# A change to a kernel

A Trainium2 kernel in Tile for eight cores. Each change is traced through the code before it is run; then its result is given, and at the end why.

## The inputs

From the reference program:

~~~python
D_MODEL = 1024
BATCH = 1
SEQ = 1024
DEPTH = 1
CHUNK = 64
Q_BLOCK = 128
HEAD_DIM_RWKV = 64
RWKV_DIM = D_MODEL // 2
RWKV_HEADS = RWKV_DIM // HEAD_DIM_RWKV
DECAY_LORA = 64
ICLR_LORA = 64
GATE_LORA = 160
GN_EPS = 64e-5
MLA_HEADS = D_MODEL // 128
Q_LORA = 384
KV_LORA = 256
QK_NOPE = 64
QK_ROPE = 32
V_HEAD = 64
QK_HEAD = QK_NOPE + QK_ROPE
ROPE_THETA = 10000.0
D_FF = 2752
LN_EPS = 1e-5
RMS_EPS = 1e-6
ALPHA = (2.0 * DEPTH) ** 0.25
BETA = (8.0 * DEPTH) ** -0.25
SHIFT_COLS = 3 * RWKV_DIM + DECAY_LORA + ICLR_LORA + GATE_LORA
MLA_COLS = Q_LORA + KV_LORA + QK_ROPE
IN_COLS = SHIFT_COLS + MLA_COLS + 2 * D_MODEL
kernel_name = "hybrid_rwkv7_mla_macaron_deepnorm"
_first_inputs = setup_float32
~~~

The reference program's inputs, by name, type and shape, before any split over the cores:

~~~text
x: bfloat16 [1, 1024, 1024]
ffn1_w1: bfloat16 [1, 1024, 2752]
ffn1_w3: bfloat16 [1, 1024, 2752]
ffn1_w2: bfloat16 [1, 2752, 1024]
ln1_g: bfloat16 [1, 1024]
ln1_b: bfloat16 [1, 1024]
w_in: bfloat16 [1, 1024, 4544]
mu_shift: bfloat16 [1, 1824]
w0: bfloat16 [1, 512]
w_decay_up: bfloat16 [1, 64, 512]
a0: bfloat16 [1, 512]
w_iclr_up: bfloat16 [1, 64, 512]
w_gate_up: bfloat16 [1, 160, 512]
k_k: bfloat16 [1, 512]
k_a: bfloat16 [1, 512]
r_k: bfloat16 [1, 8, 64]
gn_g: bfloat16 [1, 512]
gn_b: bfloat16 [1, 512]
q_norm_g: bfloat16 [1, 384]
w_q_up: bfloat16 [1, 384, 768]
kv_norm_g: bfloat16 [1, 256]
w_kv_up: bfloat16 [1, 256, 1024]
w_up_rwkv: bfloat16 [1, 512, 1024]
w_up_mla: bfloat16 [1, 512, 1024]
w_o: bfloat16 [1, 1024, 1024]
ln2_g: bfloat16 [1, 1024]
ln2_b: bfloat16 [1, 1024]
ffn2_w1: bfloat16 [1, 1024, 2752]
ffn2_w3: bfloat16 [1, 1024, 2752]
ffn2_w2: bfloat16 [1, 2752, 1024]
ln3_g: bfloat16 [1, 1024]
ln3_b: bfloat16 [1, 1024]
~~~

## The kernel

This version passes the check below. Parts that the changes do not touch are left out, as marked.

~~~python
import numpy as np
import ml_dtypes
import concourse.bass as bass
from concourse import mybir
from concourse.replica_groups import get_hbm_peer
from concourse.libnrt import PhysicalAddress, logical_to_physical_core_id, get_dma_mask_from_physical
BF = mybir.dt.bfloat16
F32 = mybir.dt.float32
AF = mybir.ActivationFunctionType
OP = mybir.AluOpType
AX = mybir.AxisListType
POOL = mybir.EngineType.Pool
G8 = [list(range(8))]
D = 1024
FF = 2752
FH = FF // 2
ALPHA = 2.0 ** 0.25
SHIFT = 1824
MLA0 = 1824
GATE0 = 2496
EM05 = float(np.exp(-0.5))
SCALE = 96.0 ** -0.5
WBUFS = 9
def input_shard_spec():
    return {
        "x": (None, ("core_a", "core_b"), None),
        "ffn1_w1": (None, None, "hbm"),
        "ffn1_w3": (None, None, "hbm"),
        "ffn1_w2": (None, "hbm", None),
    }
def _consts():
    n = 128
    i = np.arange(n)[:, None]
    j = np.arange(n)[None, :]
    cols = {}
    parts = []
    def put(name, a):
        a = np.asarray(a, np.float32)
        cols[name] = (sum(p.shape[1] for p in parts), a.shape[1])
        parts.append(a)
    put("bones", (i // 64 == j // 64))
    put("cen", np.eye(n) - (i // 64 == j // 64) / 64.0)
# ... lines 43 to 63 left out
def _core_table():
    inv = 10000.0 ** (-np.arange(0, 32, 2, dtype=np.float32) / 32)
    ang = np.arange(1024, dtype=np.float32)[:, None] * inv[None, :].astype(np.float32)
    t = np.zeros((8, 128, 40), np.float32)
    t[:, :, 0:16] = np.cos(ang).reshape(8, 128, 16)
    t[:, :, 16:32] = np.sin(ang).reshape(8, 128, 16)
    for c in range(1, 8):
        t[c, :, 32 + c - 1] = 1.0
    return t
def kernel(tc, ins, outs):
    nc = tc.nc
    V, S, T, P = nc.vector, nc.scalar, nc.tensor, nc.gpsimd
    cst_np, ccol = _consts()
    cst_d = nc.inline_tensor(cst_np, name="cst_tab")
    id_d = nc.inline_tensor(np.eye(128).astype(ml_dtypes.bfloat16), name="id_tab")
    ind_d = nc.inline_tensor((np.arange(512)[None, :] // 128 == np.arange(4)[:, None]).astype(ml_dtypes.bfloat16), name="ind_tab")
    core_d = nc.inline_tensor(_core_table(), name="core_tab")
    pid = nc.sync.partition_id()
    pid_p = nc.gpsimd.partition_id()
    par_ = pid % 2
    I = {k: (ins[k][0] if ins[k].shape[0] == 1 else ins[k]) for k in ins}
# ... lines 85 to 89 left out
    ):
        def slot():
            return wp.tile([128, 4096], BF, name="wchunk", tag="w")
        gate = [None, 0]
        loads = []
        def after(a, b, kind):
            tc.add_manual_dep(a.ins, b.ins.name, mybir.DependencyInfo(kind, mybir.DependencyReason.DATA), reason="order")
        def pin(a, b):
            after(a, b, mybir.DependencyClass.NoSync)
        def dma(out, in_):
            d = nc.sync.dma_start(out=out, in_=in_)
            if gate[0] is not None:
                after(d, gate[0], mybir.DependencyClass.Sync)
                gate[0] = None
            if gate[1]:
                if len(loads) >= gate[1]:
                    after(d, loads[-gate[1]], mybir.DependencyClass.Sync)
                loads.append(d)
        def load(t, o, src, nk, ncol):
            v = t[:, o:o + nk * ncol].rearrange("p (k f) -> p k f", k=nk)
            dma(v, src)
            return v
        def chunk(src, nk, ncol):
            return load(slot(), 0, src, nk, ncol)
        def psum(dt=F32, n=512):
            return pp.tile([128, n], dt, name="psA", tag="a", bufs=3)
        def psm(dt=F32, n=512):
            return pp.tile([128, n], dt, name="psM", tag="m", bufs=2)
        def pst_(dt=F32, n=512):
            return pp.tile([128, n], dt, name="psT", tag="t", bufs=2)
        def psg(dt=F32, n=512):
            return pp.tile([128, n], dt, name="psG", tag="g", bufs=1)
        def flat(t):
            return t[:].rearrange("p j t -> p (j t)")
        xo = sb.tile([128, D], BF, name="xo", tag="q0")
        xp = sb.tile([128, D], BF, name="xp", tag="q1")
        ident_t = sb.tile([128, 128], BF, name="ident_t")
# ... lines 127 to 133 left out
        for c in range(2):
            t = slot()
            a = load(t, 0, w1[:, :, c * 256:(c + 1) * 256], 8, 256)
            b = load(t, 2048, w3[:, :, c * 256:(c + 1) * 256], 8, 256)
            f1.append((a, b, 256))
        for c0, c1 in ((512, 1024), (1024, FH)):
            f1.append((chunk(w1[:, :, c0:c1], 8, c1 - c0), chunk(w3[:, :, c0:c1], 8, c1 - c0), c1 - c0))
        cst = sb.tile([128, cst_np.shape[1]], BF, name="cst")
        nc.sync.dma_start(out=cst[:], in_=cst_d[:, :])
        def C(name):
            a, w = ccol[name]
            return cst[:, a:a + w]
        prow = sb.tile([64, 128], BF, name="prow")
        V.memset(prow[:], 0.0)
        mu = I["mu_shift"]
        P.dma_start(out=prow[0:14, :], in_=mu[0:1792].rearrange("(r f) -> r f", f=128))
        P.dma_start(out=prow[14:15, 0:32], in_=mu[1792:1824].rearrange("(r f) -> r f", r=1))
# ... lines 151 to 160 left out
        brow = sb.tile([4, 2, 128], BF, name="brow", tag="r2")
        ind4 = sb.tile([4, 512], BF, name="ind4", tag="W")
        P.dma_start(out=ind4[:], in_=ind_d[:, :])
        P.dma_start(out=brow[:, 0, :], in_=I["w0"].rearrange("(r f) -> r f", r=4))
        P.dma_start(out=brow[:, 1, :], in_=I["a0"].rearrange("(r f) -> r f", r=4))
        ctab = sb.tile([128, 40], F32, name="ctab")
        P.dma_start(out=ctab[:], in_=core_d[bass.ds(pid_p, 1), :, :].rearrange("o p f -> (o p) f"))
        w2c = []
        for c in range(2):
            w2c.append(chunk(I["ffn1_w2"][c * 512:(c + 1) * 512, :].rearrange("(j p) d -> p j d", p=128), 4, D))
        t = slot()
        load(t, 0, I["ffn1_w2"][1024:1280, :].rearrange("(j p) d -> p j d", p=128), 2, D)
        nc.sync.dma_start(out=t[0:96, 2 * D:3 * D], in_=I["ffn1_w2"][1280:FH, :])
        w2c.append(t[:].rearrange("p (k f) -> p k f", k=4))
        lnp = {}
        def load_ln(n):
            for s in ("g", "b"):
                t = sb.tile([128, D], BF, name="lnp_" + s)
                dma(t[:], I["%s_%s" % (n, s)].partition_broadcast(128))
                lnp[n + s] = t
        load_ln("ln1")
        win = I["w_in"].rearrange("(k p) f -> p k f", p=128)
        wA = chunk(win[:, :, MLA0:MLA0 + 512], 8, 512)
        s2 = slot()
        wB = load(s2, 0, win[:, :, MLA0 + 512:MLA0 + 672], 8, 160)
        wqu = load(s2, 1280, I["w_q_up"].rearrange("(k p) f -> p k f", p=128), 3, 768)
        wrkv = {}
        wrkv["k"] = chunk(win[:, :, 512:1024], 8, 512)
        def rsqrt(out, in_, w, eps):
            t = wk.tile([128, 8], F32, name="rs_t")
            V.tensor_scalar(t[:, 0:w], in_, 1.0, eps, OP.mult, OP.add)
            P.tensor_tensor(out, t[:, 0:w], nh1[:].to_broadcast([128, w]), OP.pow)
        epsg = sb.tile([128, 1], F32, name="epsg")
        P.memset(epsg[:], 64e-5)
        c8l2 = sb.tile([128, 1], F32, name="c8l2")
        P.memset(c8l2[:], 8.0 * float(np.log(2.0)))
        eps6 = sb.tile([128, 1], F32, name="eps6")
        P.memset(eps6[:], 1e-6)
        nh1 = sb.tile([128, 1], F32, name="nh1")
        P.memset(nh1[:], -0.5)
        def layer_norm(u, n, eps, out, fill):
            st = wk.tile([128, 2, 6], F32, name="ln_st")
# ... lines 203 to 205 left out
            ag = wk.tile([128, 2], F32, name="ln_ag")
            V.bn_aggr(ag[:], st[:].rearrange("p a b -> p (a b)"))
            rs = wk.tile([128, 1], F32, name="ln_rs")
# ... lines 209 to 217 left out
            def full(o):
                for c in range(3):
                    V.scalar_tensor_tensor(o[:, sls[c]], u[:, sls[c]], rs[:], b[:, sls[c]], OP.mult, OP.add)
                P.tensor_tensor(o[:, sls[3]], u[:, sls[3]], b[:, sls[3]], OP.add)
            return full
        def keep_warm(n, first):
            p = psg()
            for _ in range(n):
                m = T.matmul(p[:], lhsT=C("zero"), rhs=cst[:, 0:512], start=True, stop=True)
                if first is not None:
                    pin(m, first)
        xT = sb.tile([128, 8, 256], BF, name="xT", tag="t4")
# ... lines 230 to 234 left out
        hT = sb.tile([128, 11, 256], BF, name="ffn1_hT", tag="t7")
        j0 = 0
        for a, b, nco in f1:
            for c0 in range(0, nco, 256):
# ... lines 239 to 247 left out
                si = wk.tile([128, 512], F32, name="ffn_si", tag="si", bufs=3)
# ... lines 249 to 252 left out
        def ffn1_out(t0, last=True):
            po = [psm(), psm()] if last else [psum(), psum()]
            for j in range(11):
                m = 96 if j == 10 else 128
                for h in range(2):
                    T.matmul(po[h][:], lhsT=hT[0:m, j, t0:t0 + 128], rhs=w2c[j // 4][0:m, j % 4, h * 512:(h + 1) * 512],
                             start=(j == 0), stop=(last and j == 10))
            return po
        pq = ffn1_out(128)
        pbf = sb.tile([128, D], BF, name="pbf", tag="q2")
        S.copy(pbf[:, 0:512], pq[0][:])
        V.tensor_copy(pbf[:, 512:1024], pq[1][:])
        prx = sb.tile([128, D], BF, name="prx", tag="q3")
# ... lines 266 to 269 left out
                cc.remote_dma(prx[:], pbf[:], remote_sem=cc.sems[0], pid=peer.peer_pid,
                              routing_id=peer.peer_routing_id, dma_engine_mask=peer.peer_dma_mask)
            cc.wait_inc(cc.sems[0], 16, acquire=[prx[:]])
        prm = sb.tile([128, 64], F32, name="prm")
        pst = psum(BF, 1024)
        T.transpose(pst[:, 0:64], prow[:], ident[0:64, 0:64])
        V.tensor_copy(prm[:], pst[:, 0:64])
        def pv(name, i):
            r, n = prm_rows[name]
            return prm[:, r + i:r + i + 1]
        omu = sb.tile([128, 15], F32, name="omu")
        V.tensor_scalar(omu[:], prm[:, 0:15], -1.0, 1.0, OP.mult, OP.add)
        der = sb.tile([128, 8], F32, name="der")
        ka0 = prm_rows["k_a"][0]
        V.tensor_scalar(der[:, 0:4], prm[:, ka0:ka0 + 4], 0.5, None, OP.mult)
        V.tensor_scalar(der[:, 4:8], prm[:, ka0:ka0 + 4], -0.5, 1.0, OP.mult, OP.add)
        rmask = sb.tile([128, 4, 128], BF, name="rmask", tag="tk")
        P.memset(rmask[:], 1.0)
        P.memset(rmask[:, :, 0:1], 0.0)
        for h in range(2):
            T.matmul(po[h][:], lhsT=ident, rhs=prx[:, h * 512:(h + 1) * 512], start=False, stop=True)
        u = sb.tile([128, D], F32, name="u")
        u_first = []
        def fill1(c, sl):
            u_first.append(V.scalar_tensor_tensor(u[:, sl], po[c][:], 0.5 / ALPHA, xo[:, sl], OP.mult, OP.add))
        h1 = sb.tile([128, D], F32, name="h1")
        h1b = sb.tile([128, D], BF, name="h1b")
        h1l = sb.tile([128, D], BF, name="h1l", tag="m0")
        hT1 = sb.tile([128, 8, 129], BF, name="hT1")
        hi = sb.tile([128, 8, 128], BF, name="hi")
        lT1 = sb.tile([128, 8, 128], BF, name="lT1", tag="m1")
        ln1_full = layer_norm(u, "ln1", 1e-5 / ALPHA ** 2, h1b, fill1)
        gate[0] = u_first[0]
        s1 = slot()
        wC = load(s1, 0, win[:, :, 1536:1824], 8, 288)
        wdec, wicl = s1[:, 2304:2816], s1[:, 2816:3328]
        dma(wdec[0:64, :], I["w_decay_up"])
        dma(wicl[64:128, :], I["w_iclr_up"])
        P.memset(wdec[64:128, :], 0.0)
        P.memset(wicl[0:64, :], 0.0)
        wrkv["v"] = chunk(win[:, :, 1024:1536], 8, 512)
        keep_warm(18, None)
        pth = [psm(BF, 512), psm(BF, 512)]
        ptl = psum(BF, 1024)
        for c in (0, 1, 2, 3, 4, 5, 6, 7):
            o = (c % 4) * 128
            T.transpose(pth[c // 4][:, o:o + 128], h1b[:, c * 128:(c + 1) * 128], ident)
        V.tensor_copy(hi[:, 0:4, :], pth[0][:].rearrange("p (k t) -> p k t", k=4))
        S.copy(hi[:, 4:8, :], pth[1][:].rearrange("p (k t) -> p k t", k=4))
        halo = sb.tile([128, 8], BF, name="halo")
        V.tensor_copy(halo[:], hi[:, :, 127])
        V.tensor_copy(hT1[:, :, 1:129], hi[:])
        ln1_full(h1)
        for c in (0, 3, 1, 2):
            sl = slice(c * 256, (c + 1) * 256)
            (P if c == 3 else V).tensor_tensor(h1l[:, sl], h1[:, sl], h1b[:, sl], OP.subtract)
        for c in range(8):
            T.transpose(ptl[:, c * 128:(c + 1) * 128], h1l[:, c * 128:(c + 1) * 128], ident)
        lT1_i = S.copy(flat(lT1), ptl[:])
        halos = sb.tile([128, 8, 8], BF, name="halos")
        with tc.collective(replica_groups=G8, shared_outs=[halos[:]], sems=1, stream="halo") as cc:
            (recv,) = cc.sems
            cc.remote_dma_broadcast_einops(halos[:], halo[:], remote_sem=recv, repeat="R p f -> S p R f")
            cc.wait_inc(recv, 16, acquire=[halos[:]])
        hsel = sb.tile([128, 8, 8], F32, name="hsel")
        V.tensor_tensor(hsel[:], halos[:], ctab[:, 32:40].unsqueeze(2).to_broadcast([128, 8, 8]), OP.mult)
        hs1 = sb.tile([128, 8], F32, name="hs1")
        V.tensor_reduce(hs1[:], hsel[:].rearrange("p r k -> p k r"), AX.X, OP.add)
        have_halo = V.tensor_copy(hT1[:, :, 0], hs1[:])
        gate[:] = [have_halo, 1]
        wrkv["r"] = chunk(win[:, :, 0:512], 8, 512)
        s3 = slot()
        wkvu = load(s3, 0, I["w_kv_up"].rearrange("(k p) f -> p k f", p=128), 2, D)
        wgu = s3[:, 2048:3072].rearrange("p (k f) -> p k f", k=2)
        P.memset(wgu[32:64, 1, :], 0.0)
        P.memset(wgu[64:128, 1, :], 0.0)
        dma(wgu[:, 0, :], I["w_gate_up"][0:128, :])
        dma(wgu[0:32, 1, :], I["w_gate_up"][128:160, :])
        wG = [chunk(win[:, :, GATE0 + 512 * q:GATE0 + 512 * (q + 1)], 8, 512) for q in range(4)]
        wum = chunk(I["w_up_mla"].rearrange("(k p) f -> p k f", p=128), 4, D)
        wur = chunk(I["w_up_rwkv"].rearrange("(k p) f -> p k f", p=128), 4, D)
        wo = [chunk(I["w_o"][c * 512:(c + 1) * 512, :].rearrange("(k p) f -> p k f", p=128), 4, D) for c in range(2)]
        load_ln("ln2")
        def proj(w, c0, m, dst):
            for k in range(8):
                T.matmul(dst, lhsT=w[:, k, c0:c0 + m], rhs=hT1[:, k, :], start=(k == 0), stop=(k == 7))
        def shift_a(src, m, mrow):
            t = wk.tile([128, 128], F32, name="sh_t", bufs=4)
            S.activation(t[0:m, :], src[:, 1:129], AF.Identity, scale=omu[0:m, mrow:mrow + 1])
            return t
        def shift(dst, src, m, mrow):
            t = shift_a(src, m, mrow)
            V.scalar_tensor_tensor(dst, src[:, 0:128], prm[0:m, mrow:mrow + 1], t[0:m, :], OP.mult, OP.add)
        def ft(name, dt=F32):
            if name in ("gT", "bg", "RB", "eN"):
                return sb.tile([128, 4, 128], dt, name=name)
            if dt is BF:
                return sb.tile([128, 4, 128], dt, name="b_" + name, tag="b1", bufs=11)
            return sb.tile([128, 4, 128], dt, name="f_" + name, tag="f2", bufs=4)
        def bc(name):
            r, n = prm_rows[name]
            return prm[:, r:r + n].unsqueeze(2).to_broadcast([128, n, 128])
        def proj2(n, jj):
            pr = psm()
            for j in range(2):
                proj(wrkv[n], (2 * jj + j) * 128, 128, pr[:, j * 129:(j + 1) * 129])
            return pr
        def shift2(t, pr, jj, row):
            ts = [shift_a(pr[:, j * 129:(j + 1) * 129], 128, row + 2 * jj + j) for j in range(2)]
            for j in range(2):
                V.scalar_tensor_tensor(t[:, 2 * jj + j, :], pr[:, j * 129:j * 129 + 128],
                                       prm[:, row + 2 * jj + j:row + 2 * jj + j + 1], ts[j][:], OP.mult, OP.add)
        def merge(main, *sides):
            for _ in main:
                for side, n in sides:
                    for _ in range(n):
                        next(side, 0)
        def drain(g):
            for _ in g:
                pass
        idb = ident.unsqueeze(1).to_broadcast([128, 4, 128])
        elb = None
        E = mybir.EngineType
        msg = sb.tile([128, 8, 192], BF, name="msg")
        lo = sb.tile([128, 3, 128], F32, name="lo")
        lob = sb.tile([128, 3, 128], BF, name="lob")
        sg = sb.tile([128, 2, 128], BF, name="sg")
        eL = sb.tile([128, 4, 129], F32, name="eL")
        Cz = sb.tile([128, 4, 2, 128], BF, name="Cz")
        Rz = sb.tile([128, 4, 2, 128], BF, name="Rz")
        P.memset(lob[:, 2, :], 0.0)
        P.memset(eL[:, :, 0:1], 1.0)
        for z in (Cz, Rz):
            P.memset(z[0:64, :, 1], 0.0)
            P.memset(z[64:128, :, 0], 0.0)
        P.memset(msg[:], 0.0)
        with tc.manual_schedule(engines={E.PE, E.DVE, E.Activation, E.Pool}):
            latf = sb.tile([128, 5, 128], BF, name="lath", tag="g0")
            latl = sb.tile([128, 5, 128], BF, name="latl", tag="g1")
            lsq = sb.tile([128, 5, 128], BF, name="lsq", tag="g2")
            plA, plB = pst_(), pst_()
            pl = [plA[:, j * 128:(j + 1) * 128] for j in range(4)] + [plB[:, 0:128]]
            def lat(s, src, js):
                for j in js:
                    w, c = (wA, j * 128) if j < 4 else (wB, 0)
                    for k in range(8):
                        T.matmul(pl[j], lhsT=w[:, k, c:c + 128], rhs=src[:, k, :], start=False, stop=False, skip_group_check=True)
                if 4 in js:
                    for k in range(8):
                        T.matmul(plB[:, 128:160], lhsT=src[:, k, :], rhs=wB[:, k, 128:160], start=False, stop=False,
                                 skip_group_check=True)
            T.matmul(plA[:], lhsT=C("zero"), rhs=cst[:, 0:512], start=True, stop=False)
            T.matmul(plB[:], lhsT=C("zero"), rhs=cst[:, 0:512], start=True, stop=False)
            lat(0, hi, (0, 1, 2, 3, 4))
            pw, pa_ = psum(), psum()
            for p, b in ((pw, 0), (pa_, 1)):
                T.matmul(p[:], lhsT=brow[:, b, :], rhs=ind4[:], start=True, stop=False)
            pc = psum()
            proj(wC, 0, 128, pc[:, 0:129])
            shift(lo[:, 0, :], pc[:, 0:129], 128, 12)
            S.activation(lob[0:64, 0, :], lo[0:64, 0, :], AF.Tanh)
            V.tensor_copy(lob[64:128, 0, :], lo[64:128, 0, :])
            kf = ft("p_k", BF)
            pk0 = proj2("k", 0)
# ... lines 434 to 441 left out
            S.activation(flat(ta), pa_[:], AF.Tanh, scale=0.5)
            V.tensor_scalar(flat(lw), flat(lw), 1.0, None, OP.add)
            Lc = ft("Lc")
            V.tensor_tensor_scan(flat(Lc), flat(rmask), flat(lw), 0.0, OP.mult, OP.add)
# ... lines 446 to 456 left out
            raw = wk.tile([128, 4, 129], BF, name="sh_0", tag="si", bufs=3)
            t1 = wk.tile([128, 4, 128], F32, name="sh_1", tag="si", bufs=3)
            t2 = wk.tile([128, 4, 128], F32, name="sh_2", tag="si", bufs=3)
            raw_out = []
            def vproj(jj):
                pr = proj2("v", jj)
                raw_out.append((raw[:, 2 * jj:2 * jj + 2, :], pr[:, 0:258].rearrange("p (j t) -> p j t", j=2)))
            vproj(0)
            lat(1, lT1[:], (0,))
# ... lines 466 to 472 left out
            V.tensor_tensor(ke[:], kk[:], eL[:, :, 0:128], OP.mult)
            V.tensor_scalar(flat(rn), pn[:], 1e-24, None, OP.max)
            V.scalar_tensor_tensor(flat(ab), flat(ta), 1.0, flat(eN), OP.add, OP.mult)
            V.tensor_tensor(flat(kk), flat(kk), flat(ab), OP.mult)
# ... lines 477 to 490 left out
            rms = sb.tile([128, 2], F32, name="rms")
            rst = sb.tile([128, 2], F32, name="rst")
            qpe = sb.tile([128, 9, 32], F32, name="qpe", tag="g3")
            def latf_out(j):
                S.activation(latf[:, j, :], pl[j], AF.Identity, scale=prm[:, ng0 + j:ng0 + j + 1])
            for j in range(4):
                latf_out(j)
            AA = sb.tile([128, 2, 8, 128], BF, name="AA", tag="u")
            ATc, ALc = AA[:, 0], AA[:, 1]
            ATr = sb.tile([128, 8, 128], BF, name="ATr")
            AKc = sb.tile([128, 8, 128], BF, name="AKc", tag="t4")
            AKr = sb.tile([128, 8, 128], BF, name="AKr", tag="m0")
            def heads(p, lh, z, g, swap=False):
                for i in range(4):
                    h = 4 * g + i
                    a, b = lh[:, h // 2, :], z[:, h // 2, h % 2, :]
                    T.matmul(p[:, i * 128:(i + 1) * 128], lhsT=b if swap else a, rhs=a if swap else b, start=True, stop=True)
            def masked(dst, p, mask, g):
                V.tensor_tensor(dst[:, 4 * g:4 * g + 4, :], p[:].rearrange("p (h t) -> p h t", h=4),
                                C(mask).unsqueeze(1).to_broadcast([128, 4, 128]), OP.mult)
            def masked_slow(dst, p, mask, g):
                dv = dst[:, 4 * g:4 * g + 4, :]
                S.copy(dv, p[:].rearrange("p (h t) -> p h t", h=4))
                P.tensor_tensor(dv, dv, C(mask).unsqueeze(1).to_broadcast([128, 4, 128]), OP.mult)
            def unmasked(dst, p, g):
                S.copy(dst[:, 4 * g:4 * g + 4, :], p[:].rearrange("p (h t) -> p h t", h=4))
            lv = {}
            def level(l, g, eng, src):
                t = sb.tile([128, 4, 128], BF, name="lv%d_%d" % (l, g))
                eng.tensor_tensor(t[:], src, C("lv%d" % l).unsqueeze(1).to_broadcast([128, 4, 128]), OP.mult)
                lv[l, g] = t
            Dm, Dt, pt_ = [None, None], [None, None], []
            for g in range(2):
                p = psum()
                heads(p, bh, Cz, g)
                pt_.append(p)
            def latl_out(j):
                V.scalar_tensor_tensor(latl[:, j, :], pl[j], prm[:, ng0 + j:ng0 + j + 1], latf[:, j, :], OP.mult, OP.subtract)
# ... lines 529 to 531 left out
            for g in range(2):
                level(0, g, V, pt_[g][:].rearrange("p (h t) -> p h t", h=4))
                Dt[g] = wk.tile([128, 4, 128], BF, name="Dt%d" % g, bufs=1)
# ... lines 535 to 542 left out
            for g in range(2):
                Dm[g] = wk.tile([128, 4, 128], BF, name="Dm%d" % g, bufs=1)
# ... lines 545 to 548 left out
            def half(ap, l, odd):
                return ap.rearrange("p (n two b) -> p n two b", two=2, b=1 << l)[:, :, odd, :]
            zt = [wk.tile([128, 2, 256], BF, name="Z%d" % g, bufs=1) for g in range(2)]
            ut = [wk.tile([128, 2, 256], BF, name="Y%d" % g, bufs=1) for g in range(2)]
            def product(g, l, mat, rhs, mask, odd, dst):
                p = psum()
                for i in range(4):
                    T.matmul(p[:, i * 64:(i + 1) * 64], lhsT=mat[:, 4 * g + i, :], rhs=half(rhs[g][:, i, :], l, odd),
                             start=True, stop=True)
                mk = half(C(mask), l, odd).unsqueeze(1).to_broadcast([128, 4, 64 >> l, 1 << l])
                V.tensor_tensor(dst[g][:, l % 2, :].rearrange("p (h n b) -> p h n b", h=4, b=1 << l),
                                p[:, 0:256].rearrange("p (h n b) -> p h n b", h=4, b=1 << l), mk, OP.mult)
            def grow(g, l, mat, d, z, odd):
                p = psum()
                T.matmul(p[:, 0:256], lhsT=ident, rhs=half(flat(d[g]), l, odd), start=True, stop=False)
                for i in range(4):
                    T.matmul(p[:, i * 64:(i + 1) * 64], lhsT=mat[g][:, i, :], rhs=z[g][:, l % 2, i * 64:(i + 1) * 64],
                             start=False, stop=(i == 3))
                S.copy(half(flat(d[g]), l, odd), p[:, 0:256].rearrange("p (n b) -> p n b", b=1 << l))
# ... lines 568 to 587 left out
            X = sb.tile([128, 8, 128], BF, name="X", tag="r2")
            tok = {}
            def token_major(n, src):
                ptt = psm(BF, 1024)
                for j in range(4):
                    T.transpose(ptt[:, j * 128:(j + 1) * 128], src[:, j, :], ident)
                t = sb.tile([128, 512], BF, name="tok_" + n, tag="tk" if n == "k" else "tok_" + n)
                S.copy(t[:], ptt[:, 0:512])
                tok[n] = t
# ... lines 597 to 638 left out
            tg = sb.tile([128, 16, 128], BF, name="tg")
            def gate_tiles(qs):
                for q in qs:
                    p = psum() if q == 3 else psg()
                    for j in range(4):
                        for k in range(8):
                            T.matmul(p[:, j * 128:(j + 1) * 128], lhsT=wG[q][:, k, j * 128:(j + 1) * 128], rhs=hi[:, k, :],
                                     start=(k == 0), stop=(k == 7))
                        yield
                    S.activation(tg[:, 4 * q:4 * q + 4, :].rearrange("p j t -> p (j t)"), p[:], AF.Tanh, scale=0.5)
                    yield
# ... lines 650 to 674 left out
            def bonus():
                pb_ = psm()
                T.matmul(pb_[:], lhsT=C("bones"), rhs=flat(rk2), start=True, stop=True)
                yield
                V.tensor_tensor(flat(bg), pb_[:], flat(vf), OP.mult)
                P.tensor_tensor(bg[:], bg[:], bc("gn_b"), OP.add)
                P.tensor_tensor(flat(bg), flat(bg), flat(gT), OP.mult)
                P.tensor_tensor(gT[:], gT[:], bc("gn_g"), OP.mult)
                yield
            def gates():
                yield from gate_side()
                yield from gate_tiles((0, 1))
                yield from bonus()
                yield from gate_tiles((2, 3))
                S.preload_act_table_set("natural_log_exp_and_others")
                yield
            snd = sb.tile([128, 8, 448], BF, name="snd", tag="t7")
            rcv = sb.tile([128, 8, 448], BF, name="rcv")
            def mla():
# ... lines 694 to 711 left out
                def lo_part(n, hs, pv):
                    if n == "q":
                        V.scalar_tensor_tensor(snd[:, hs, 96:160], pv[:, :, 0:64], rst[:, 0:1], snd[:, hs, 0:64], OP.mult,
                                               OP.subtract)
                    else:
                        V.scalar_tensor_tensor(snd[:, hs, 288:352], pv[:, :, 0:64], rst[:, 1:2], snd[:, hs, 192:256], OP.mult,
                                               OP.subtract)
                last = None
                rt = sb.tile([128, 4, 9, 16], F32, name="rt", tag="r3")
                for n, g in (("q", 0), ("q", 1), ("k", 0), ("k", 1)):
# ... lines 722 to 750 left out
                rp = sb.tile([128, 9, 32], F32, name="rp", tag="g2")
# ... lines 752 to 765 left out
            g_rhs, g_mla = rhs(), mla()
            g_gate = gates()
            for n, _ in enumerate(inverse()):
                next(g_mla, 0)
                next(g_rhs, 0)
                if n >= 5:
                    next(g_gate, 0)
            drain(g_rhs)
            def receptance():
                for g in range(2):
                    p = psum()
                    heads(p, bh, Rz, g)
                    masked(ATr, p, "maskiu", g)
                    yield
                for g in range(2):
                    p = psum()
                    heads(p, kh, Rz, g)
                    masked_slow(AKr, p, "maskiu", g)
                    yield
            W = sb.tile([128, 8, 128], BF, name="W", tag="W")
            def solve():
                xs, ys = [None, None], [None, None]
                for g in range(2):
                    px = psm()
                    xs[g] = wk.tile([128, 4, 128], BF, name="Z%d" % g, bufs=1)
                    for i in range(4):
                        T.matmul(px[:, i * 128:(i + 1) * 128], lhsT=Dt[g][:, i, :], rhs=X[:, 4 * g + i, :], start=True, stop=True)
                    (S.copy if g == 0 else V.tensor_copy)(flat(xs[g]), px[:])
                yield
                for g in range(2):
                    py = psm()
                    for i in range(4):
                        T.matmul(py[:, i * 128:(i + 1) * 128], lhsT=lv[6, g][:, i, :], rhs=xs[g][:, i, :], start=True, stop=True)
                    ys[g] = wk.tile([128, 4, 128], BF, name="Y%d" % g, bufs=1)
                    (S.copy if g == 0 else V.tensor_copy)(flat(ys[g]), py[:])
                yield
                for g in range(2):
                    pw2 = psm()
                    T.matmul(pw2[:], lhsT=ident, rhs=flat(xs[g]), start=True, stop=False)
                    for i in range(4):
                        T.matmul(pw2[:, i * 128:(i + 1) * 128], lhsT=Dt[g][:, i, :], rhs=ys[g][:, i, :], start=False, stop=(i == 3))
                    (S.copy if g == 0 else V.tensor_copy)(W[:, 4 * g:4 * g + 4].rearrange("p h f -> p (h f)"), pw2[:])
                yield
            qk = {}
            def qk_t():
                for n, o, tg_ in (("qh", 0, "q0"), ("kh", 192, "q1"), ("ql", 96, "q2"), ("kl", 288, "q3")):
                    t = sb.tile([96, 8, 128], BF, name="T_" + n, tag=tg_)
                    p = pst_(BF, 1024)
                    for i in range(8):
                        T.transpose(p[0:96, i * 128:(i + 1) * 128], rcv[:, i, o:o + 96], ident)
                    S.copy(flat(t)[:, 0:416], p[0:96, 0:416])
                    V.tensor_copy(flat(t)[:, 416:1024], p[0:96, 416:1024])
                    qk[n] = flat(t)
                    yield
            drain(g_mla)
            g_qk = qk_t()
            g_rec = receptance()
            for n, _ in enumerate(solve()):
                next(g_gate, 0)
                next(g_rec, 0)
            pm, pm2 = psm(), psm()
            for h in range(8):
                j, par = h // 2, h % 2
                o = pm[par * 64:par * 64 + 64, j * 64:(j + 1) * 64]
                o2 = pm2[par * 64:par * 64 + 64, j * 64:(j + 1) * 64]
                hc = slice(h * 64, h * 64 + 64)
                T.matmul(o, lhsT=W[:, h, 0:64], rhs=tok["b"][:, hc], start=True, stop=False)
                T.matmul(o, lhsT=ident[:, par * 64:par * 64 + 64], rhs=dP[:, j, par * 64:par * 64 + 64],
                         start=False, stop=True)
                T.matmul(o2, lhsT=tok["b"][:, hc], rhs=W[:, h, 64:128], start=True, stop=False)
                T.matmul(o2, lhsT=tok["k"][:, hc], rhs=tok["v"][:, hc], start=False, stop=True)
            pmv, pmv2 = (p[:, 0:256].rearrange("p (j c) -> p j c", j=4) for p in (pm, pm2))
            msgv = msg[:].rearrange("p (j q) c -> p j q c", q=2)
            for par in range(2):
                ps_ = slice(par * 64, par * 64 + 64)
                V.tensor_copy(msgv[ps_, :, par, par * 64:par * 64 + 64], pmv[ps_])
                S.copy(msgv[ps_, :, par, 128:192], pmv2[ps_])
            mrc = sb.tile([128, 8, 192], BF, name="mrc", tag="r3")
            with tc.collective(replica_groups=G8, shared_outs=[mrc[:]], sems=1, stream="chunk") as cc:
                (recv,) = cc.sems
                cc.remote_dma_broadcast_einops(mrc[:], msg[:], remote_sem=recv, rearrange="R p S f -> S p R f")
                cc.wait_inc(recv, 16, acquire=[mrc[:]])
            drain(g_rec)
            drain(g_qk)
            SS = sb.tile([128, 8, 64], BF, name="SS", tag="g2")
            P.memset(SS[:, 0, :], 0.0)
            osd = sb.tile([128, 8, 64], BF, name="osd", tag="g0")
            def attend(i):
                nk = 128 * (i + 1)
                qs = slice(i * 128, i * 128 + 128)
                mx = wk.tile([128, 8], F32, name="mx", bufs=4)
                pss = []
                for b, c0 in enumerate(range(0, nk, 512)):
                    c1 = min(nk, c0 + 512)
                    ps_s = psum()
                    w = c1 - c0
                    T.matmul(ps_s[:, 0:w], lhsT=qk["qh"][:, qs], rhs=qk["kh"][:, c0:c1], start=True, stop=False)
                    if c1 == nk:
                        T.matmul(ps_s[:, w - 64:w], lhsT=C("amaskl")[0:96, :], rhs=C("amaskr")[0:96, :], start=False,
                                 stop=False, skip_group_check=True)
                    T.matmul(ps_s[:, 0:w], lhsT=qk["ql"][:, qs], rhs=qk["kh"][:, c0:c1], start=False, stop=False)
                    T.matmul(ps_s[:, 0:w], lhsT=qk["qh"][:, qs], rhs=qk["kl"][:, c0:c1], start=False, stop=True)
                    V.reduce_max(mx[:, b:b + 1], ps_s[:, 0:w], AX.X)
                    pss.append((ps_s, c0, w))
                if len(pss) == 2:
                    V.tensor_scalar(mx[:, 2:3], mx[:, 0:1], mx[:, 1:2], -SCALE, OP.max, OP.mult)
                else:
                    V.tensor_scalar(mx[:, 2:3], mx[:, 0:1], -SCALE, None, OP.mult)
                pr_ = wk.tile([128, 1024], BF, name="prob", tag="si", bufs=3)
                for b, (ps_s, c0, w) in enumerate(pss):
                    S.activation(pr_[:, c0:c0 + w], ps_s[:, 0:w], AF.Exp, bias=mx[:, 2:3], scale=SCALE,
                                 accum_out=mx[:, 3 + b:4 + b])
                yield
                if len(pss) == 2:
                    V.tensor_tensor(mx[:, 3:4], mx[:, 3:4], mx[:, 4:5], OP.add)
                V.reciprocal(mx[:, 5:6], mx[:, 3:4])
                ptp = pst_(BF, 1024)
                for c in range(i + 1):
                    T.transpose(ptp[:, c * 128:(c + 1) * 128], pr_[:, c * 128:(c + 1) * 128], ident)
                pT = wk.tile([128, 8, 128], BF, name="probT")
                (V.tensor_copy if i % 2 else S.copy)(pT[:, 0:i + 1, :].rearrange("p a b -> p (a b)"), ptp[:, 0:nk])
                yield
                po_ = pst_()
                for c in range(i + 1):
                    T.matmul(po_[:, 0:64], lhsT=pT[:, c, :], rhs=rcv[:, c, 384:448], start=(c == 0), stop=(c == i))
                V.tensor_scalar(osd[:, i, :], po_[:, 0:64], mx[:, 5:6], None, OP.mult)
            def attention(blocks):
                live = []
                for i in list(blocks) + [None, None]:
                    if i is not None:
                        live.append(attend(i))
                    for g in reversed(live):
                        if next(g, 0) == 0:
                            live.remove(g)
                        yield
            def scan():
                for c in range(7):
                    pS = psm()
                    T.matmul(pS[:, 0:64], lhsT=ident, rhs=mrc[:, c, 128:192], start=True, stop=False)
                    T.matmul(pS[:, 0:64], lhsT=mrc[:, c, 0:128], rhs=SS[:, c, :], start=False, stop=True)
                    V.tensor_copy(SS[:, c + 1, :], pS[:, 0:64])
                    yield
            def output_side():
                pR = psm()
                for h in range(8):
                    j, par = h // 2, h % 2
                    T.matmul(pR[par * 64:par * 64 + 64, j * 128:(j + 1) * 128], lhsT=W[:, h, 0:64], rhs=ATr[:, h, :],
                             start=True, stop=True)
                pRv = pR[:].rearrange("p (j t) -> p j t", j=4)
                for par in range(2):
                    ps_ = slice(par * 64, par * 64 + 64)
                    V.tensor_tensor(RB[ps_], pRv[ps_], Rz[ps_, :, par, :], OP.add)
                yield
            src_ = sb.tile([128, 8, 64], BF, name="Src", tag="g3")
            def tail_streams():
                yield
                yield
                yield
                yield
                yield from scan()
                with tc.collective(replica_groups=G8, shared_outs=[src_[:]], sems=1, stream="state") as cc:
                    (recv,) = cc.sems
                    cc.remote_dma_broadcast_einops(src_[:], SS[:], remote_sem=recv, rearrange="R p S f -> S p R f")
                    cc.wait_inc(recv, 16, acquire=[src_[:]])
                yield
                yield from output_side()
                pY = psm()
                T.matmul(pY[:], lhsT=C("zero"), rhs=cst[:, 0:512], start=True, stop=False)
                def py(h):
                    return pY[h % 2 * 64:h % 2 * 64 + 64, h // 2 * 128:(h // 2 + 1) * 128]
                for h in range(8):
                    T.matmul(py(h), lhsT=W[:, h, 64:128], rhs=ATr[:, h, :], start=False, stop=False, skip_group_check=True)
                    T.matmul(py(h), lhsT=tok["v"][:, h * 64:h * 64 + 64], rhs=AKr[:, h, :], start=False, stop=False,
                             skip_group_check=True)
                yield
                for h in range(8):
                    T.matmul(py(h), lhsT=src_[:, h, :], rhs=RB[:, h // 2, :], start=False, stop=False, skip_group_check=True)
                T.matmul(pY[:], lhsT=C("zero"), rhs=cst[:, 0:512], start=False, stop=True)
                S.copy(flat(yb), pY[:])
                yield
                pyc = psm()
                T.matmul(pyc[:], lhsT=C("cen"), rhs=flat(yb), start=True, stop=True)
                S.activation(flat(ysq), pyc[:], AF.Square)
                yield
                pvr = psm()
                T.matmul(pvr[:], lhsT=C("bones"), rhs=flat(ysq), start=True, stop=True)
                V.tensor_tensor(flat(yc), pyc[:], flat(gT), OP.mult)
                out_["pvr"] = pvr
            out_ = {}
            yr = ft("yr")
            yz = ft("yz", BF)
            yb, ysq, yc = ft("yb", BF), ft("ysq", BF), ft("yc")
            g_tail = tail_streams()
            merge(attention(range(7, -1, -1)), (g_tail, 1), (g_gate, 1))
            orc = sb.tile([128, 8, 64], BF, name="orc", tag="g1")
            with tc.collective(replica_groups=G8, shared_outs=[orc[:]], sems=1, stream="att") as cc:
                (recv,) = cc.sems
                cc.remote_dma_broadcast_einops(orc[:], osd[:], remote_sem=recv, rearrange="R p S f -> S p R f")
                cc.wait_inc(recv, 16, acquire=[orc[:]])
            drain(g_gate)
            drain(g_tail)
            S.activation(flat(yr), out_["pvr"][:], AF.Ln, scale=1.0 / 64, bias=epsg[:])
            S.activation(flat(yr), flat(yr), AF.Exp, scale=-0.5)
            V.tensor_tensor(flat(yc), flat(yc), flat(yr), OP.mult)
            V.tensor_tensor(flat(yz), flat(yc), flat(bg), OP.add)
            mix = sb.tile([128, 8, 128], BF, name="mix", tag="r2")
            mxb = sb.tile([128, 8, 128], BF, name="mxb", tag="m1")
            def up(w, src, g, p):
                for i in range(4):
                    d = (4 * g + i) * 128
                    for k in range(4):
                        T.matmul(p[:, i * 128:(i + 1) * 128], lhsT=w[:, k, d:d + 128], rhs=src[:, k, :],
                                 start=(k == 0), stop=(k == 3))
            for g in range(2):
                p = psum()
                up(wur, yz, g, p)
                V.scalar_tensor_tensor(flat(mix)[:, g * 512:(g + 1) * 512],
                                       tg[:, 4 * g:4 * g + 4, :].rearrange("p j t -> p (j t)"), 1.0, p[:], OP.add, OP.mult)
                if g == 1:
                    continue
                oT = ft("oT", BF)
                p = pst_(BF, 1024)
                orf = orc[:].rearrange("p h f -> p (h f)")
                for j in range(4):
                    T.transpose(p[:, j * 128:(j + 1) * 128], orf[:, j * 128:(j + 1) * 128], ident)
                S.copy(flat(oT), p[:, 0:512])
            for g in range(2):
                p = psum()
                up(wum, oT, g, p)
                sl = slice(g * 512, (g + 1) * 512)
                t = wk.tile([128, 512], F32, name="mixt", tag="si", bufs=3)
                V.scalar_tensor_tensor(t[:], tg[:, 8 + 4 * g:12 + 4 * g, :].rearrange("p j t -> p (j t)"), 1.0, p[:], OP.add,
                                       OP.mult)
                V.tensor_tensor(flat(mxb)[:, sl], t[:], flat(mix)[:, sl], OP.add)
            po = [pst_(), pst_()]
            for k0 in (0, 4):
                for h, k in [(h, k) for h in range(2) for k in range(k0, k0 + 4)]:
                    last_wo = T.matmul(po[h][:], lhsT=mxb[:, k, :], rhs=wo[k // 4][:, k % 4, h * 512:(h + 1) * 512],
                             start=(k == 0), stop=(k == 7))
        u2 = sb.tile([128, D], F32, name="u")
        def fill2(c, sl):
            V.scalar_tensor_tensor(u2[:, sl], po[c][:], 0.5 / ALPHA, h1[:, sl], OP.mult, OP.add)
        h2 = sb.tile([128, D], F32, name="h1")
        h2b = sb.tile([128, D], BF, name="h1b")
        ln2_full = layer_norm(u2, "ln2", 1e-5 / ALPHA ** 2, h2b, fill2)
        keep_warm(16, last_wo)
        hT2 = sb.tile([128, 8, 128], BF, name="hT2", tag="m0")
        pth = [psum(BF, 512), psum(BF, 512)]
        for c in (0, 1, 2, 3, 4, 5, 6, 7):
            o = (c % 4) * 128
            T.transpose(pth[c // 4][:, o:o + 128], h2b[:, c * 128:(c + 1) * 128], ident)
        V.tensor_copy(hT2[:, 0:4, :].rearrange("p k t -> p (k t)"), pth[0][:])
        S.copy(hT2[:, 4:8, :].rearrange("p k t -> p (k t)"), pth[1][:])
        ln2_full(h2)
        w1 = I["ffn2_w1"].rearrange("(k p) f -> p k f", p=128)
        w3 = I["ffn2_w3"].rearrange("(k p) f -> p k f", p=128)
        f2 = []
        gate[:] = [None, 1]
        for c in range(6):
            c0 = c * 512
            nco = min(512, FF - c0)
            if c == 3:
                gate[1] = 0
            f2.append((chunk(w1[:, :, c0:c0 + nco], 8, nco), chunk(w3[:, :, c0:c0 + nco], 8, nco), nco))
        w2c = []
        for c in range(5):
            w2c.append(chunk(I["ffn2_w2"][c * 512:(c + 1) * 512, :].rearrange("(j p) d -> p j d", p=128), 4, D))
        t = slot()
        load(t, 0, I["ffn2_w2"][2560:2688, :].rearrange("(j p) d -> p j d", p=128), 1, D)
        dma(t[0:64, D:2 * D], I["ffn2_w2"][2688:FF, :])
        w2c.append(t[:].rearrange("p (k f) -> p k f", k=4))
        load_ln("ln3")
        hT = sb.tile([128, 22, 128], BF, name="ffn2_hT", tag="t7")
        for c in range(6):
            a, b, nco = f2[c]
            pa, pb = pst_(), psum()
            for w, pt in ((a, pa), (b, pb)):
                for j in range((nco + 127) // 128):
                    m = min(128, nco - j * 128)
                    for k in range(8):
                        T.matmul(pt[0:m, j * 128:(j + 1) * 128], lhsT=w[:, k, j * 128:j * 128 + m],
                                 rhs=hT2[:, k, :], start=(k == 0), stop=(k == 7))
            si = wk.tile([128, 512], F32, name="ffn_si", tag="si", bufs=3)
            for m, j0, j1 in ([(128, 0, 4)] if nco == 512 else [(128, 0, 1), (64, 1, 2)]):
                sl = slice(j0 * 128, j1 * 128)
                S.activation(si[0:m, sl], pa[0:m, sl], AF.Silu)
                V.tensor_tensor(hT[0:m, c * 4 + j0:c * 4 + j1, :].rearrange("p j t -> p (j t)"),
                                si[0:m, sl], pb[0:m, sl], OP.mult)
        po = [psm(), psm()]
        for j0, j1 in ((0, 14), (14, 22)):
            for j, h in ([(j, h) for j in range(j0, j1) for h in range(2)] if j0 == 0 else
                         [(j, h) for h in range(2) for j in range(j0, j1)]):
                m = 64 if j == 21 else 128
                T.matmul(po[h][:], lhsT=hT[0:m, j, :], rhs=w2c[j // 4][0:m, j % 4, h * 512:(h + 1) * 512],
                         start=(j == 0), stop=(j == 21))
        u3 = sb.tile([128, D], F32, name="u")
        def fill3(c, sl):
            V.scalar_tensor_tensor(u3[:, sl], po[c][:], 0.5 / ALPHA, h2[:, sl], OP.mult, OP.add)
        ot = sb.tile([128, D], BF, name="h1b")
        layer_norm(u3, "ln3", 1e-5 / ALPHA ** 2, ot, fill3)
        nc.sync.dma_start(out=outs[0][0, 0:128, :], in_=ot[:])
        ev = [sb.tile([128, D], BF, name="ev%d" % r, tag=t_) for r, t_ in enumerate(("q0", "q1", "q2", "q3", "r2", "W", "m1", "tg"))]
        for t in ev[1:]:
            P.memset(t[:], 0.0)
        evv = [t[:] for t in ev]
        order = (1, 2, 4, 5, 6, 3, 7)
        with tc.collective(replica_groups=G8, shared_outs=evv[1:], sems=7, stream="out") as cc:
            for arm in tc.SwitchCoreId([POOL], n=512):
                rank = arm.logical % 8
                base, node = arm.logical - rank, arm.node_id_4
                p0 = logical_to_physical_core_id(base, node)
                pa0 = PhysicalAddress.from_phys(p0, node_id=node)
                if rank:
                    cc.remote_dma(evv[rank], ot[:], remote_sem=cc.sems[rank - 1], pid=pa0.pnc,
                                  routing_id=pa0.rid, dma_engine_mask=get_dma_mask_from_physical(arm.pa.phys, p0))
                else:
                    cc.wait_entry_barrier(synchronizes=evv[1:])
                    for r in order:
                        n = get_dma_mask_from_physical(logical_to_physical_core_id(base + r, node), p0).bit_count()
                        cc.wait_inc(cc.sems[r - 1], n, acquire=[evv[r]])
        ov = outs[0][0].rearrange("(r p) f -> r p f", p=128)
        with tc.If(pid == 0):
            for r in order:
                nc.sync.dma_start(out=ov[r], in_=evv[r])
~~~

## The check

Each version is built for the chip and then run in the instruction-level simulator with its race detector on. The run must end, and the outputs must be finite and agree with the reference within bounds. A version can fail by a data race, a semaphore race, a deadlock, NaN or inf, wrong values, a read of memory that it has not written, or a refusal by the build. The simulator fills memory that was never written with NaN and refuses most reads of bytes that still belong to an earlier tile. Tile gives a tile its slot at its first write; tiles of one tag take their slots in the order in which the code first writes them, while other ready work may be reordered; a deadlock over slots is found when the kernel is built. The race detector takes semaphore waits and drains, with what follows from them, as order. Queue order serves between TensorE's matmuls and transposes, except in the row-tile case below; on another engine it does not order a compute instruction's write after an earlier compute instruction's read, whatever the distance. It also counts as data races, when nothing orders them, two engines on one PSUM bank and 32-partition quadrant, reads included; two matmuls from different row tiles of one tiling mode into one bank and quadrant; and two Pool instructions in which different Q7 cores both read or both write the same 16 partitions, the cores being counted from each operand's start partition. A wait on an engine's compute instruction covers its earlier compute instructions. Most reads of SBUF or PSUM bytes last written under another tensor's name are refused, padding included.

## Change 1, to the kernel above

~~~diff
--- before.py
+++ after.py
@@ -891,13 +891,12 @@
                 V.tensor_scalar(osd[:, i, :], po_[:, 0:64], mx[:, 5:6], None, OP.mult)
             def attention(blocks):
                 live = []
-                for i in list(blocks) + [None, None]:
-                    if i is not None:
-                        live.append(attend(i))
-                    for g in reversed(live):
-                        if next(g, 0) == 0:
-                            live.remove(g)
-                        yield
+                for grp in list(blocks) + [(), ()]:
+                    live.append([attend(i) for i in grp])
+                    for gs in reversed(live[-3:]):
+                        for g in gs:
+                            next(g, 0)
+                            yield
             def scan():
                 for c in range(7):
                     pS = psm()
@@ -956,7 +955,7 @@
             yz = ft("yz", BF)
             yb, ysq, yc = ft("yb", BF), ft("ysq", BF), ft("yc")
             g_tail = tail_streams()
-            merge(attention(range(7, -1, -1)), (g_tail, 1), (g_gate, 1))
+            merge(attention(((7,), (6,), (5,), (4,), (3, 0), (2, 1))), (g_tail, 1), (g_gate, 1))
             orc = sb.tile([128, 8, 64], BF, name="orc", tag="g1")
             with tc.collective(replica_groups=G8, shared_outs=[orc[:]], sems=1, stream="att") as cc:
                 (recv,) = cc.sems
~~~

### Trace

1. The diff in order.
   - Hunk 1 rewrites `attention`. `blocks` now holds tuples, `live` holds lists of `attend` generators, and each trip advances `live[-3:]` newest first, with one `yield` per advance. `attend` itself is unchanged. The tags it uses are mx (`bufs=4`), si (`bufs=3`), probT (default bufs of `wk`), PSUM "a" (3 slots) and PSUM "t" (2 slots).
   - Hunk 2 passes `((7,), (6,), (5,), (4,), (3, 0), (2, 1))` instead of `range(7, -1, -1)`. No shapes, semaphores or index expressions change.

2. Does every generator still run to its end? `attend` has two `yield`s, so it has three stages, s1, s2 and s3. There are 8 trips (6 groups and two empty tuples).
   - Trip 1: s1(7).
   - Trip 2: s1(6), s2(7).
   - Trip 3: s1(5), s2(6), s3(7).
   - Trip 4: s1(4), s2(5), s3(6).
   - Trip 5: s1(3), s1(0), s2(4), s3(5).
   - Trip 6: s1(2), s1(1), s2(3), s2(0), s3(4).
   - Trip 7: s2(2), s2(1), s3(3), s3(0).
   - Trip 8: s3(2), s3(1).

   Every block gets three advances. The yields are 1+2+3+3+4+5+4+2 = 24, and the old code also gave 8·3 = 24, so `merge` advances the sides equally often. All eight `osd[:, i, :]` are written. Coverage is intact.

3. Side steps. Tail step n follows yield n. Steps 1 to 4 are empty, 5 to 11 are the scan, 12 is the state collective, 13 is `output_side`, 14 and 15 are the `pY` matmuls, 16 is `pyc`, and 17 is `pvr`. In the new order s1(2) is advance 14, s1(1) is 15, s2(3) is 16, s2(0) is 17 and s3(4) is 18. The number of steps is unchanged, so the producers of `SS`, `RB` and `ysq` still come before their readers in code.

4. Tag si: `pr_ = wk.tile([128, 1024], BF, name="prob", tag="si", bufs=3)`. It is written by Exp in s1 and last read by the transposes in s2. At advance 15 pr3, pr0 and pr2 are live, so pr1 is a fourth tile for three slots. Is that a cycle? Exp of block 1 on ScalarE needs the transposes of pr3, which are on TensorE at advance 16. Before them TensorE has tail step 15, whose matmuls read `src_` and `RB`, and neither of those depends on a later ScalarE instruction. The gate step puts a Tanh and the next group's first matmul in separate steps, so psG adds no backward edge here. The slot causes a stall and no cycle by itself.

5. Tag mx: `mx = wk.tile([128, 8], F32, name="mx", bufs=4)`. Its first write is `V.reduce_max(mx[:, b:b + 1], ps_s[:, 0:w], AX.X)` in s1. Its last access is `V.tensor_scalar(osd[:, i, :], po_[:, 0:64], mx[:, 5:6], None, OP.mult)` in s3. Both are on VectorE. First writes in code order are 7, 6, 5, 4, 3, 0, 2, 1.
   - mx7, mx6, mx5 and mx4 fill the four slots.
   - mx3 (advance 10) needs mx7, whose s3 was advance 6. It is free.
   - mx0 (advance 11) needs mx6, whose s3 was advance 9. It is free.
   - mx2 (advance 14) needs mx5, whose s3 was advance 13. It is free.
   - mx1 (advance 15) finds mx4, mx3, mx0 and mx2 all unreleased, so five are live for four slots. The earliest release is mx4 at s3(4), advance 18.

   Could VectorE take s3(4) first? The code stands under `tc.manual_schedule(engines={E.PE, E.DVE, E.Activation, E.Pool})`, which names VectorE, so its instructions keep code order there. The Trainium skill gives the VectorE queue as strict FIFO as well. `V.reduce_max` of block 1 therefore stands ahead of the `V.tensor_scalar` that frees its slot, on the same queue. The instruction waits for a later one on its own engine, and the cycle closes with no other engine involved.

6. Was the old maximum lower? In the old order a trip starts s1(i) with i+1 and i+2 unfinished, so three mx tiles were live against four slots. The pair groups raise that to five.

7. Tags probT and t. `pT` (name probT) takes the default bufs of `wk`, and the pool line is left out. Live `pT` tiles reach pT4, pT3 and pT0 after s2(0). In trip 7 the code order is ptp2, pT2, ptp1, pT1, po3, po0.
   - `pst_` has two slots, held then by ptp2 and ptp1. po3 needs one of them, and each is freed only by the copy into pT2 or pT1.
   - With two probT slots, pT3 and pT0 hold both until the po3 and po0 matmuls read them. The copies wait for po3 and po3 waits for the copies, which is a second cycle.
   - With three slots pT2 takes the one of pT4 and the chain moves on.

   The count is unseen, so this does not carry the verdict.

8. PSUM "a". Each of blocks 3, 0, 2 and 1 takes one bank, since nk ≤ 512. At s1(1) the three previous tiles of blocks 3, 0 and 2 are released by their Exp. The q == 3 gate tile also draws on this tag, and it is released by its Tanh. No cycle stands here on its own.

9. Values and masks. `c1 == nk` holds in the single pass for nk = 128, 256, 384 and 512, so the diagonal mask columns `w - 64:w` are placed as before. Sums and maxima are per block and the order of blocks does not enter. No wrong value or unwritten read follows from the reordering.

10. Weighing. Coverage, values and side-step order hold. The certain fault is mx1: it needs a fifth slot at advance 15, and the release comes from a VectorE instruction at advance 18 behind it in the same ordered queue. It does not depend on timing. The probT and "t" cycle would be a second one under two buffers. The forecast is a deadlock over slots, found when the kernel is built.

Verdict before the run: it deadlocks (chance of passing: 4 in 100).

### Result

The version deadlocked.

~~~text
concourse.bass_interp.DeadlockException: Deadlock detected!
Tile ev7_2827 (needed by I-2834, InstMemset from kernel.py::1068) is waiting for a slot of tag 'tg' of pool 'sb' (bufs=1); all of that tag's slots are held by tg_1059.
Tile lnp_g_2362 (needed by I-2363, InstDMACopy from kernel.py::100) is waiting for a slot of tag 'lnp_g' (without tag= or offset=, a tile's tag is its name) of pool 'sb' (bufs=1); all of that tag's slots are held by lnp_g_725.
Tile lnp_b_2364 (needed by I-2365, InstDMACopy from kernel.py::100) is waiting for a slot of tag 'lnp_b' (without tag= or offset=, a tile's tag is its name) of pool 'sb' (bufs=1); all of that tag's slots are held by lnp_b_727.
Tile mx_2075 (needed by I-2081, InstTensorReduce from kernel.py::868) is waiting for a slot of tag 'mx' (without tag= or offset=, a tile's tag is its name) of pool 'wk' (bufs=4); all of that tag's slots are held by mx_1879, mx_1951, mx_1966, mx_2039.
Tile wchunk_2335 (needed by I-2336, InstDMACopy from kernel.py::100) is waiting for a slot of tag 'w' of pool 'wp' (bufs=9); all of that tag's slots are held by wchunk_2325, wchunk_2327, wchunk_2329, wchunk_2331, wchunk_2333, wchunk_717, wchunk_719, wchunk_721, wchunk_723.
If the tiles on a line above must be live at the same time, raise bufs= for their tag or give some of them another tag.
Core 0, ins I-2082, InstTensorScalarPtr from kernel.py::873 deadlocked waiting for instruction I-2081, InstTensorReduce from kernel.py::868 to complete in instruction I-2082
Core 0, ins I-2084, InstActivation from kernel.py::876 deadlocked waiting for instruction I-2082, InstTensorScalarPtr from kernel.py::873 to complete in instruction I-2084
Core 0, ins I-2084, InstActivation from kernel.py::876 deadlocked waiting for instruction I-2081, InstTensorReduce from kernel.py::868 to complete in instruction I-2084
[cut]
~~~

## Trying a fix

Step 5 found it: I-2081 at 868 is block 1's `reduce_max`; mx_2075 is its tile, and mx_1879, mx_1951, mx_1966, mx_2039 belong to blocks 4, 3, 0, 2. Advancing groups oldest first supplies the releases, and also step 7's for probT; a fifth mx buffer would not.

~~~diff
--- before.py
+++ after.py
@@ -894,5 +894,5 @@
                 for grp in list(blocks) + [(), ()]:
                     live.append([attend(i) for i in grp])
-                    for gs in reversed(live[-3:]):
+                    for gs in live[-3:]:
                         for g in gs:
                             next(g, 0)
~~~

Trip 6 becomes s3(4), s2(3), s2(0), s1(2), s1(1): four mx tiles and at most two pr_ tiles live. Trip 7 runs s3(3), s3(0) before s2(2), s2(1), so two probT slots suffice. Each slot's release then precedes its next claim in code. The pairs, the 24 yields and the space totals stay. The remaining risk is a new interleaving of attention with the tail and gate steps, in lines partly left out; it weighs little. Chance of passing: 91 in 100.

The patched version passed the check.

The run confirms that oldest-first stepping ends the build's deadlock; it was not run on a chip. The patch cures the fault by real program order and keeps the pairs. It gives up newest-first issue, so a new group's scores now stand behind older stages. "a fifth mx buffer would not" holds only for probT with two slots, a left-out default: `bufs=5` would supply mx's missing slot. No run tried it.

## Why change 1 failed

The deciding rule comes from the code: `tc.manual_schedule` keeps VectorE in code order, so when the last access that frees a slot and the first write that needs it are both on VectorE, the freeing one must stand first. Here four `mx` tiles hold the slots at block 1's `reduce_max`, and the earliest release is block 4's `V.tensor_scalar`, three advances later. Before the change each trip started one block while two were unfinished. At most three `mx` tiles were then live for four slots, which protected the same `attend` lines.

On a chip. The build stops while the instructions are being ordered, so no program exists and nothing reaches a chip.

The trace in hindsight. The forecast was right. Step 5 decided it, and recounting the 24 advances gives the same places.

The message bears out the `mx` count of step 5. Step 7's second cycle, on probT and tag "t", rested on the left-out default of `wk`. The message does not name those tags, so it stays open; with two probT slots it would follow as traced. The patched version does not have it, since its order keeps at most two `pT` tiles live and finishes blocks 3 and 0 before blocks 2 and 1 make their copies.

To carry over. When a software pipeline is regrouped so that one trip starts two items, recount the live tiles of every tag from first write to last use against `bufs`. Check whether the releasing instruction stands later on the same fixed-order engine as the write that waits, or waits, through other engines or slots, for that write. A release that stands later in the code on another engine is only a stall if no such chain leads back. If there is a cycle, finishing older items before starting new ones can supply the release without another buffer.
